# A change to a kernel

A Trainium2 kernel in Tile. Each change is traced through the code before it is run; then its result is given, and at the end why.

## The inputs

From the reference program:

~~~python
D_MODEL = 2048
BATCH = 1
SEQ = 256
DEPTH = 1
GRID_W = 64
GM_GROUPS = 8
GM_HEAD = 128
GM_WIDTH = GM_GROUPS * GM_HEAD
CHUNK = 128
NA_HEADS = 16
NA_HEAD_DIM = 64
NA_WIDTH = NA_HEADS * NA_HEAD_DIM
NA_KR = 8
NA_KC = 16
N_BRANCH = 2
IN_COLS = 2 * GM_WIDTH + 3 * NA_WIDTH + N_BRANCH * D_MODEL
D_FF = 5504
CONV_W = 3
RMS_EPS = 1e-6
LN_EPS = 1e-5
NEG_INF = -1e30
kernel_name = "hybrid_gmlp_natten_convffn_encoder"
_drawn_inputs = setup_inputs
def setup_inputs(seed: int = 0) -> dict:
    key = jax.random.key(seed)
    ks = jax.random.split(key, 17)
    f32 = jnp.float32
    n = lambda k, s: jax.random.normal(k, s, f32)
    return {
        "x": n(ks[0], (BATCH, SEQ, D_MODEL)),
        "norm_mix": 1.0 + 0.1 * n(ks[1], (DEPTH, D_MODEL)),
        "w_in": n(ks[2], (DEPTH, D_MODEL, IN_COLS)) * D_MODEL ** -0.5,
        "gm_ln_g": 1.0 + 0.1 * n(ks[3], (DEPTH, GM_WIDTH)),
        "gm_ln_b": 0.01 * n(ks[4], (DEPTH, GM_WIDTH)),
        "gm_w_s": n(ks[5], (DEPTH, GM_GROUPS, CHUNK, CHUNK)) * CHUNK ** -0.5,
        "gm_b_s": 1.0 + 0.1 * n(ks[6], (DEPTH, GM_GROUPS, CHUNK)),
        "na_rpb": 0.5 * n(ks[7], (DEPTH, NA_HEADS, 2 * NA_KR - 1, 2 * NA_KC - 1)),
        "w_branch": n(ks[8], (DEPTH, GM_WIDTH + NA_WIDTH, D_MODEL)) * GM_WIDTH ** -0.5,
        "w_out": n(ks[9], (DEPTH, D_MODEL, D_MODEL)) * D_MODEL ** -0.5,
        "norm_ffn": 1.0 + 0.1 * n(ks[10], (DEPTH, D_MODEL)),
        "w_up": n(ks[11], (DEPTH, D_MODEL, 2 * D_FF)) * D_MODEL ** -0.5,
        "conv_k": n(ks[12], (DEPTH, CONV_W, 2 * D_FF)) * CONV_W ** -0.5,
        "conv_b": 0.01 * n(ks[13], (DEPTH, 2 * D_FF)),
        "w_down": n(ks[14], (DEPTH, D_FF, D_MODEL)) * D_FF ** -0.5,
        "norm_final": 1.0 + 0.1 * n(ks[15], (D_MODEL,)),
    }
def setup_inputs(seed=0):
    import zlib
    import numpy as np
    out = dict(_drawn_inputs(seed))
    spreads = {}
    factors = {'gm_ln_b': 8.0, 'conv_b': 8.0}
    for name, (base, spread) in spreads.items():
        noise = np.random.default_rng([zlib.crc32(name.encode()), seed]).standard_normal(out[name].shape)
        drawn = base * np.exp(spread * noise) if base else spread * noise
        out[name] = __import__('jax').numpy.asarray(drawn.astype(out[name].dtype))
    for name, factor in factors.items():
        out[name] = (out[name] * factor).astype(out[name].dtype)
    return out
~~~

## The kernel

This version passes the check below. Parts that the changes do not touch are left out, as marked.

~~~python
from contextlib import ExitStack
import concourse.bass as bass
import concourse.tile as tile
from concourse import mybir
from concourse._compat import with_exitstack
from concourse.masks import make_identity
F32 = mybir.dt.float32
F32R = mybir.dt.float32r
AF = mybir.ActivationFunctionType
OP = mybir.AluOpType
AX = mybir.AxisListType
PSUM = bass.MemoryType.PSUM
T = 256
D = 2048
NT = T // 128
KD = D // 128
GMW = 1024
GMG = 8
HEADS = 16
NAW = 1024
DFF = 5504
NF = DFF // 128
IN_COLS = 2 * GMW + 3 * NAW + 2 * D
U0, V0, Q0, K0, VA0, GA0, GB0 = 0, 1024, 2048, 3072, 4096, 5120, 7168
RPB_R, RPB_C = 15, 31
NEG = -1e30
ROWS = T // 64
NBLK = 4
WIN = 32
WIN0 = (0, 8, 24, 32)
UNION = 40
HPG = 4
RUN = (ROWS - 1) * RPB_C + WIN
RMS_EPS = 1e-6
LN_EPS = 1e-5
LOAD_AHEAD = 5
SPLIT_AHEAD = 3
WAKE = 17
V_QUADS, V_ORDER = ((5, 6), (0, 1, 6, 7, 8, 9, 10, 11, 12, 13, 2, 3, 4, 5, 14, 15))
VA_QUADS, VA_ORDER = ((2, 4, 6), (6, 7, 0, 1, 2, 3, 10, 11, 4, 5, 14, 15, 12, 13, 8, 9))
X_TURN = ((0, 0), (3, 1), (1, 2), (4, 2), (5, 3), (2, 4), (6, 6), (7, 9))
SPLIT_TO = (3, 4, 4, 7, 8, 8, 11, 12, 12)
STATS_AT, NORM_AT, LN_AT, LATE_AT, ATTN_AT = ((7, 8, 10, 11, 13, 14, 15, 16), 17, 31, 33, 2)
LOAD_ROWS, LOAD_WS, LOAD_LN, LOAD_LATE = ((8, 11, 14, 17), 30, (24, 26, 28), 20)
GELU_AT = (21, 18)
X_SUMS = ((1, 3, 4), (2, 6, 9), (6, 18, 19))
GATE_PAIRS = (2, 4, 6)
GATE_QUADS = ((2, 4, 6), (1, 3, 5))
GATE_ORDER = (tuple(range(16)), (0, 1, 4, 5, 2, 3, 8, 9, 6, 7, 12, 13, 10, 11, 14, 15))
OUT_PAIRS = (3, 5)
OUT_QUADS = ((3, 5), (1, 3))
OUT_ORDER = (tuple(range(16)), (0, 1, 6, 7, 2, 3, 10, 11, 4, 5, 8, 9, 12, 13, 14, 15))
TURN_X2 = (13, 1)
Y_GAP = 224
DOWN_PAIRS = (3, 5, 7, 9, 10, 12, 14, 16, 17, 19)
DOWN_QUADS = (DOWN_PAIRS, (2, 4, 6, 8, 9, 11, 13, 14, 16, 18))
@with_exitstack
def trunk_kernel(ctx, tc, x, x_t, vecs, w_in, ln_g, ln_b, w_st, b_s, rpb, w_branch, w_out, w_up, w_down,
# ... lines 59 to 61 left out
    def pool(name, side="left", bufs=1, space=None):
        kw = {} if space is None else {"space": space}
        st = ExitStack()
        p = st.enter_context(tc.tile_pool(name=name, bufs=bufs, side=side, reuse_waits="tile", **kw))
        return p, st
    def keep(name, side="left", bufs=1, space=None):
        p, st = pool(name, side, bufs, space)
        ctx.push(st)
        return p
    psum = keep("psum", bufs=8, space=PSUM)
    const = keep("const")
    wpool = keep("weights")
    tmp = keep("tmp")
    hpool = keep("hT")
    ypool, y_st = pool("yT", "right")
    junk = tmp.tile([128, 512], F32, name="junk")
    def bank():
        return psum.tile([128, 512], F32, name="bank")
    pieces = []
    def plan(src, row0, nk, blocks):
        first = len(pieces)
        for k in range(0, nk, 2):
            pieces.append((src, row0 + k * 128, min(2, nk - k), blocks, 128 * src.shape[-1]))
        return first
    def plan_wide(src, row0, order, c0):
        first = len(pieces)
        for k in order:
            pieces.append((src, row0 + k * 128, 2, (c0, 512, 1, 0), 512))
        return first
    raw, split_t = {}, {}
    whole, units = {}, {}
    n_loaded = [0]
    n_split = [0]
    def load_to(n):
        while n_loaded[0] < min(n, len(pieces)):
# ... lines 97 to 102 left out
            w = wpool.tile([128, 2, 512], F32, name="wraw", bufs=LOAD_AHEAD)
# ... lines 104 to 107 left out
            elif nb == 1:
                nc.sync.dma_start(
                    w[:, :kn, :cn],
                    bass.AP(tensor=src.tensor, offset=src.offset + r0 * ld + c0,
                            ap=[[ld, 128], [step, kn], [1, cn]]))
            else:
                for b in range(nb):
                    nc.sync.dma_start(
                        w[:, :kn, b * cn:(b + 1) * cn],
                        bass.AP(tensor=src.tensor, offset=src.offset + r0 * ld + c0 + b * cs,
                                ap=[[ld, 128], [step, kn], [1, cn]]))
            raw[i] = w
            if i in whole:
                whole[i] = w
    def split_to(n):
        while n_split[0] < min(n, len(pieces)):
# ... lines 124 to 127 left out
            h = wpool.tile([128, 2, 512], F32R, name="whi", bufs=SPLIT_AHEAD + 1)
            l = wpool.tile([128, 2, 512], F32R, name="wlo", bufs=SPLIT_AHEAD + 1)
            m = cn * nb
            def part(k):
                nc.scalar.activation(h[:, k, :m], w[:, k, :m], AF.Copy)
                nc.vector.tensor_sub(l[:, k, :m], w[:, k, :m], h[:, k, :m].bitcast(F32))
# ... lines 134 to 147 left out
    def at(i, f):
        tasks.setdefault(i, []).append(f)
    cur = [0]
    def run_tasks(i):
        while tasks.get(i):
            tasks[i].pop(0)()
    def begin(i):
        cur[0] = i
        load_to(i + LOAD_AHEAD)
        if i < len(SPLIT_TO):
            run_tasks(i)
            split_to(SPLIT_TO[i])
        else:
            split_to(i + SPLIT_AHEAD + 1)
            run_tasks(i)
    def natural(src, row0, nk, c0, cn, acts, done):
        n0 = plan(src, row0, nk, (c0, cn, 1, 0))
        return ("nat", n0, nk, cn, acts, done)
    def stationary(src, row0, nk, c0, cn, nb, cs, acts, done):
        n0 = plan(src, row0, nk, (c0, cn, nb, cs))
        return ("ws", n0, nk, cn * nb, acts, done)
    def spread_products(g, ps, i, h, l):
        kind, n0, nk, m, acts, done = g
        k0 = 2 * (i - n0)
        def high(k):
            for b, p in enumerate(ps):
                nc.tensor.matmul(p, h[:, k - k0, b * 128:(b + 1) * 128], acts(k), start=k == 0, stop=k == nk - 1)
        def low(k):
            for b, p in enumerate(ps):
                nc.tensor.matmul(p[:, :T], l[:, k - k0, b * 128:(b + 1) * 128], acts(k)[:, 0, :],
                                 start=False, stop=False)
# ... lines 179 to 188 left out
    def products(g, ps, i, b, h, l):
        kind, n0, nk, m, acts, done = g
        k0 = 2 * (i - n0)
        for kk in range(min(2, nk - k0)):
# ... lines 193 to 199 left out
            nc.tensor.matmul(p, xl, h[:, kk, :m], start=False, stop=False)
            nc.tensor.matmul(p, xh, l[:, kk, :m], start=False, stop=sp)
    lows = []
    def run_group(g, by_block=0):
        kind, n0, nk, m, acts, done = g
        nblk = NT if kind == "nat" else m // 128
        n1 = n0 + (nk + 1) // 2
        ps = None
        for i in range(n0, n1 - by_block):
            begin(i)
            h, l = split_t.pop(i)
# ... lines 211 to 215 left out
            for b in range(nblk):
                products(g, ps, i, b, h, l)
        if not by_block:
            done(ps, n1)
            return
        for b in range(nblk):
            for i in range(n1 - by_block, n1):
                if b == 0:
                    begin(i)
                products(g, ps, i, b, *split_t[i])
            done(ps, b)
    def wide(src, row0, order, c0, acts, quads, room, done, sums=None, odd=None, stored=None, split_room=None):
        n0 = plan_wide(src, row0, order, c0)
        boxes = {}
        for n, q in enumerate(quads):
            i = n0 + 2 * q
            own = odd if odd and n % 2 else split_room or room
            whole[i] = whole[i + 1] = None
            units[i], units[i + 1] = 1, 2
            b = boxes[q] = {}
            if stored:
                b["acts"] = {}
                at(i - 4, lambda b=b, k=order[2 * q]: stored(k // 2, b["acts"]))
            else:
                b["acts"] = sums[order[2 * q]]
            at(i - 3, lambda i=i, b=b: weight_sums(i, b, room))
            at(i - 2, lambda b=b, own=own: weight_sums_split(b, own))
        return ("wide", n0, order, acts, quads, boxes, done)
    def sum_acts_at(i, j, box, pair, room, name, early=False):
        at(i, lambda: act_sums(pair(), box, room, early))
        at(j, lambda: act_sums_split(box, room, name))
    def triple(p, x, h, l, st, sp):
        xh, xl = x
        nc.tensor.matmul(p, xh, h, start=st, stop=False)
        nc.tensor.matmul(p, xl, h, start=False, stop=False)
        nc.tensor.matmul(p, xh, l, start=False, stop=sp)
    def act_blocks(w, a11, a21, a12, a22):
        s3, n1, p2, s4 = (w[:, n * 128:(n + 1) * 128] for n in range(4))
        nc.vector.tensor_sub(s3, a11, a21)
        nc.vector.tensor_sub(n1, a22, a21)
        nc.vector.tensor_add(p2, n1, a11)
        nc.vector.tensor_sub(s4, a12, p2)
    def act_sums(a, box, room, early):
        w = room("f", F32)
        f = w[:, 0].rearrange("p (k t) -> p k t", k=2)
        if early:
            for kk in range(2):
                nc.scalar.activation(f[:, kk], xr[:, 2 * a + kk], AF.Copy, scale=gmix[:, 2 * a + kk:2 * a + kk + 1])
        else:
            nc.vector.tensor_add(f, a[:, :, 0, :].bitcast(F32), a[:, :, 1, :].bitcast(F32))
        act_blocks(w[:, 1], *(f[:, k, t * 128:(t + 1) * 128] for k in range(2) for t in range(2)))
        box["w"] = w
    def act_sums_split(box, room, name):
        w = box.pop("w")
        o = room(name, F32R)
        nc.scalar.activation(o[:, 0], w[:, 1], AF.Copy)
        nc.vector.tensor_sub(o[:, 1], w[:, 1], o[:, 0].bitcast(F32))
        box["s"] = sums_of(o)
    def sums_of(o):
        return [(o[:, 0, n * 128:(n + 1) * 128], o[:, 1, n * 128:(n + 1) * 128]) for n in range(4)]
    def weight_sums(i, box, room):
        r0, r1 = whole.pop(i), whole.pop(i + 1)
        t13, t24 = room("t13", F32), room("t24", F32)
        nc.vector.tensor_add(t13[:, 0], r0[:, 0], r0[:, 1])
        nc.vector.tensor_add(t24[:, 1], t13[:, 0], r1[:, 1])
        nc.vector.tensor_add(t13[:, 1], r0[:, 1], r1[:, 1])
        nc.vector.tensor_add(t24[:, 0], r1[:, 0], t24[:, 1])
        box["w"] = (t13, t24)
    def weight_sums_split(box, room):
        u = []
        for name, t in zip(("13", "24"), box.pop("w")):
            h, l = room("h" + name, F32R), room("l" + name, F32R)
            nc.scalar.activation(h, t, AF.Copy)
            nc.vector.tensor_sub(l, t, h.bitcast(F32))
            u.append((h, l))
        box["t"] = {1: [x[:, 0] for x in u[0]], 3: [x[:, 1] for x in u[0]],
                    2: [x[:, 1] for x in u[1]], 4: [x[:, 0] for x in u[1]]}
    def run_wide(g, tail=0):
        kind, n0, order, acts, quads, boxes, done = g
        n1 = n0 + len(order)
        P = C = None
        def x_of(k, t):
            a = acts(k)
            return a[:, 0, t * 128:(t + 1) * 128], a[:, 1, t * 128:(t + 1) * 128]
        def plain(i, t, c):
            h, l = split_t[i]
            triple(C[t][c], x_of(order[i - n0], t), h[:, c], l[:, c], i == n0, i == n1 - 1)
        for i in range(n0, n1 - tail):
            begin(i)
            q, r = divmod(i - n0, 2)
            if C is None:
                c = [bank() for _ in range(4)]
                C = [c[:2], c[2:]]
            if q not in quads:
                for t, c in ((0, 0), (0, 1), (1, 0), (1, 1)) if i > 1 else ((0, 0), (1, 0), (0, 1), (1, 1)):
                    plain(i, t, c)
                split_t.pop(i)
                continue
            st, sp = q == quads[0], q == quads[-1]
            k, k1 = order[2 * q:2 * q + 2]
            if r == 0:
                if st:
                    P = [bank() for _ in range(4)]
                (h0, l0), (h1, l1) = split_t[i], split_t[i + 1]
                triple(P[0], x_of(k, 0), h0[:, 0], l0[:, 0], st, sp)
                triple(C[0][0], x_of(k1, 0), h1[:, 0], l1[:, 0], False, False)
                triple(C[0][1], boxes[q]["acts"]["s"][3], h1[:, 1], l1[:, 1], False, False)
                split_t.pop(i)
                split_t.pop(i + 1)
                continue
            S, W = boxes[q]["acts"]["s"], boxes[q]["t"]
            triple(P[1], S[1], *W[1], st, sp)
            triple(P[3], S[0], *W[3], st, sp)
            triple(P[2], S[2], *W[2], st, sp)
            triple(C[1][0], x_of(k1, 1), *W[4], False, False)
            if sp:
                done[0](P, i)
        if not tail:
            done[1](C, n1)
            return
        for t in range(NT):
            for c in range(2):
                for i in range(n1 - tail, n1):
                    if t == 0 and c == 0:
                        begin(i)
                    plain(i, t, c)
                done[1](C, t, c)
    def finish_tasks():
        i = cur[0] + 1
        while any(tasks.values()):
            run_tasks(i)
            i += 1
    ident = const.tile([128, 128], F32)
    make_identity(nc, ident)
    xin, xin_st = pool("xin")
    xs = xin.tile([128, NT, D], F32)
    xr = xin.tile([128, KD, T], F32, name="xr")
    def load_x(c0, n):
        nc.sync.dma_start(xs[:, :, c0:c0 + n],
                          bass.AP(tensor=x.tensor, offset=x.offset + c0, ap=[[D, 128], [128 * D, NT], [1, n]]))
    def load_xt(k, n, queue=None):
        (queue or nc.sync).dma_start(xr[:, k:k + n], x_t[:, k:k + n])
    gmix = const.tile([128, KD], F32)
    gffn = const.tile([128, KD], F32)
    ck = const.tile([128, 4, 2 * NF], F32)
    nc.scalar.dma_start(gmix, vecs[:, 0:KD])
    load_xt(1, 1, nc.scalar)
    def load_late():
        nc.sync.dma_start(gffn, vecs[:, KD:2 * KD])
        nc.sync.dma_start(ck.rearrange("p a b -> p (a b)"), vecs[:, 2 * KD:])
    def load_ws():
        nc.sync.dma_start(gm_pool["wsT"], w_st)
    one = const.tile([128, 1], F32)
    nc.vector.memset(one, 1.0)
    def sqrt_ready():
        nc.scalar.activation(one, one, AF.Sqrt)
    sqrt_ready()
    wake = bank()
    def keep_awake(n):
        for _ in range(n):
            nc.tensor.transpose(wake[:, :128], ident, ident)
    keep_awake(WAKE)
    def rstd(name, ssum, n, eps):
        w = ssum.shape[-1]
        a = const.tile([128, w], F32, name=name + "_a")
        r = const.tile([128, w], F32, name=name + "_r")
        s = const.tile([128, w], F32, name=name + "_s")
        nc.vector.tensor_scalar(a, ssum, 1.0 / n, float(eps), op0=OP.mult, op1=OP.add)
        nc.scalar.activation(s, a, AF.Sqrt)
        nc.vector.reciprocal(r, s)
        nc.vector.tensor_mul(s, r, r)
        nc.vector.tensor_mul(s, s, a)
        nc.vector.tensor_scalar(s, s, -0.5, 1.5, op0=OP.mult, op1=OP.add)
        nc.vector.tensor_mul(r, r, s)
        return r
    def bcast_cols(r):
        rb = const.tile([128, T], F32, name="rb")
        p = bank()
        for t in range(NT):
            nc.tensor.matmul(p[:, t * 128:(t + 1) * 128], r[:, t:t + 1].to_broadcast([128, 128]), ident,
                             start=True, stop=True)
        nc.scalar.activation(rb, p[:, :T], AF.Copy)
        return rb
    def split_pair(p, dsts, gs):
        for kk in range(2):
            nc.scalar.activation(dsts[kk][:, 0, :], p[:, kk * T:(kk + 1) * T], AF.Copy,
                                 scale=1.0 if gs is None else gs[:, kk:kk + 1])
        for kk in range(2):
            hi, lo, v = dsts[kk][:, 0, :].bitcast(F32), dsts[kk][:, 1, :], p[:, kk * T:(kk + 1) * T]
            if gs is None:
                nc.vector.tensor_sub(lo, v, hi)
            else:
                nc.vector.scalar_tensor_tensor(lo, v, gs[:, kk:kk + 1], hi, op0=OP.mult, op1=OP.subtract)
    def split_plain(p, dst):
        nc.scalar.activation(dst[:, 0, :], p, AF.Copy)
        nc.vector.tensor_sub(dst[:, 1, :], p, dst[:, 0, :].bitcast(F32))
    def new_pair(p, name):
        t = p.tile([128, 2, 2, T], F32R, name=name)
        pair_of[p, name] = t
        return [t[:, kk] for kk in range(2)]
# ... lines 416 to 418 left out
    x_pairs = [pair_of[hpool, f"h{c}"] for c in range(KD // 2)]
    def x_split(k):
        a, g = xT[k], gmix[:, k:k + 1]
        nc.scalar.activation(a[:, 0, :], xr[:, k], AF.Copy, scale=g)
        nc.vector.scalar_tensor_tensor(a[:, 1, :], xr[:, k], g, a[:, 0, :].bitcast(F32), op0=OP.mult, op1=OP.subtract)
    def x_chunk(c):
        for k in (2 * c, 2 * c + 1):
            x_split(k)
    yT = []
    first_rooms = ("t13", "t24", "h13", "h24", "l13", "l24", "s0", "s1", "s2")
    def first_room(name, dt):
        return ypool.tile([128, 2, 512], dt, name=f"y{first_rooms.index('t13' if name == 'f' else name)}")
    def open_y():
        for k in range(KD // 2):
            yT.extend(new_pair(ypool, f"y{k}"))
        ypool.tile([128, Y_GAP // 4], F32, name="gap")
# ... lines 435 to 437 left out
    def post_sums(P, x, spare):
        p1, p5, p6, p7 = P
        (x11, x12), (x21, x22) = x
        nc.scalar.activation(x11, p1, AF.Copy)
        nc.vector.tensor_sub(spare, x11, p6)
        nc.vector.tensor_add(x12, p5, spare)
        nc.vector.tensor_add(x21, p7, spare)
        nc.vector.tensor_add(x22, p5, x21)
    def add_sums(ps, x):
        for t in range(NT):
            for c in range(2):
                (nc.vector.tensor_sub if c else nc.vector.tensor_add)(x[t][c], ps[t][c], x[t][c])
    def ev_v_sums(P, i):
        def go():
            v = gm_pool["v"] = [gm_pool["p"].tile([128, GMW], F32, name=f"vg{t}") for t in range(NT)]
            gm_pool["v4"] = [[v[t][:, c * 512:(c + 1) * 512] for c in range(2)] for t in range(NT)]
            post_sums(P, gm_pool["v4"], junk)
        at(i + 1, go)
    def ev_v(ps, i):
        add_sums(ps, gm_pool["v4"])
        su = gm_pool["sum"] = const.tile([128, NT], F32, name="vsum")
        def gelu(t):
            v = gm_pool["v"][t]
            nc.scalar.activation(v, v, AF.Gelu_apprx_tanh, scale=st1["r"][:, t:t + 1], accum_out=su[:, t:t + 1])
        for t in range(NT):
            at(GELU_AT[t], lambda t=t: gelu(t))
        at(LN_AT, ln_stats)
    def ln_stats():
        i = cur[0]
        nm = const.tile([128, NT], F32, name="nmu")
        s2 = const.tile([128, NT], F32, name="vs2")
        s4 = const.tile([128, NT, 2], F32, name="vs4")
        nr = const.tile([128, NT], F32, name="nmr")
        su = gm_pool["sum"]
        nc.vector.tensor_scalar(nm, su, -1.0 / GMW, None, op0=OP.mult)
        box = {}
        def squares(t):
            for c in range(2):
                nc.scalar.activation(junk, gm_pool["v"][t][:, c * 512:(c + 1) * 512], AF.Square,
                                     bias=nm[:, t:t + 1], accum_out=s4[:, t, c:c + 1])
        def scale():
            nc.vector.tensor_add(s2, s4[:, :, 0], s4[:, :, 1])
            box["r"] = rstd("ln", s2, GMW, LN_EPS)
            nc.vector.tensor_mul(nr, nm, box["r"])
        def normal(t):
            v = gm_pool["v"][t]
            nc.scalar.activation(v, v, AF.Identity, scale=box["r"][:, t:t + 1], bias=nr[:, t:t + 1])
        def affine(t):
            v = gm_pool["v"][t]
            nc.vector.tensor_mul(v, v, gm_pool["g"])
            nc.vector.tensor_add(v, v, gm_pool["b"])
# ... lines 489 to 494 left out
    def ev_u(j):
        def done(ps, i):
            G = gm_pool["p"]
            if j == 0:
                gm_pool["u"] = [G.tile([128, T], F32, name=f"u{b}") for b in range(8)]
# ... lines 500 to 502 left out
            def act():
                for b in range(4):
                    nc.scalar.activation(gm_pool["u"][j * 4 + b], us[b], AF.Gelu_apprx_tanh)
# ... lines 506 to 509 left out
    def combine(ps):
        outs = []
        bs = []
        for p in ps:
            t = tmp.tile([128, T], F32, name="tb", bufs=3)
            nc.scalar.activation(t, p[:, T:], AF.Copy)
            a = tmp.tile([128, T], F32, name="ta", bufs=6)
            nc.vector.tensor_add(a, p[:, :T], t)
            outs.append(a)
        return outs
    def mix(g):
        p = bank()
        for t in range(NT):
            nc.tensor.matmul(p[:, t * 128:(t + 1) * 128], gm_pool["v"][t][:, g * 128:(g + 1) * 128],
                             gm_pool["wsT"][:, g, :], start=True, stop=True)
        y = gm_pool["p"].tile([128, T], F32, name="ya", bufs=1)
        for t in range(NT):
            nc.vector.tensor_add(y[:, t * 128:(t + 1) * 128], p[:, t * 128:(t + 1) * 128], gm_pool["bs"][:, g, :])
        nc.vector.tensor_mul(y, y, gm_pool["u"][g])
        split_plain(y, yT[g])
    at_pool = {}
    def ev_va_sums(P, i):
        def go():
            va = at_pool["va"] = [first_room(n, F32) for n in ("t13", "t24")]
            at_pool["va4"] = [[v[:, c] for c in range(2)] for v in va]
            post_sums(P, at_pool["va4"], junk)
        at(i + 1, go)
# ... lines 537 to 539 left out
        def scale():
            for t in range(NT):
                nc.scalar.activation(va[t], va[t], AF.Copy, scale=st1["r"][:, t:t + 1])
        def windows(r):
            for b in range(NBLK):
                c0 = (r % 2) * 64 + WIN0[b]
                nc.gpsimd.dma_start(at_pool["v"][r * WIN:(r + 1) * WIN, b, :],
                                    va[r // 2][c0:c0 + WIN].rearrange("p a b -> p (a b)"))
# ... lines 548 to 551 left out
    def in_blocks(t):
        return t.rearrange("p (r b c) -> p b c r", r=ROWS, b=NBLK)[:, :, ::-1, ::-1]
    def packed(t):
        return t.rearrange("p (b c r) -> p b c r", b=NBLK, r=ROWS)
    def ev_qk(j):
        def done(ps, i):
            a = combine(ps)
            rows_of = (slice(0, 64), slice(64, 128))
            def spread(b):
                A = at_pool["p"]
                q, k, hp = a[b], a[2 + b], 2 * j + b
                KL = at_pool["kl"]
                nc.vector.tensor_mul(q, q, st1["rb"])
                nc.vector.tensor_mul(k, k, st1["rb"])
                Q, K = [], []
                for s in range(2):
                    own, oth = rows_of[s], rows_of[1 - s]
                    qs = A.tile([128, T], F32R, name=f"qs{s}")
                    ks = A.tile([128, T], F32R, name=f"ks{s}")
# ... lines 571 to 582 left out
    def bias_start(i, g):
        A = at_pool["p"]
        runs = []
        def load(b, r):
            t, half = divmod(b, 2)
            if b % 2 == 0 and r == 0:
                runs.append(A.tile([128, HPG, 128], F32, name=f"run{t}"))
            nc.gpsimd.dma_start(
                runs[t][half * 64 + r:half * 64 + 64:ROWS, :, :RUN],
                bass.AP(tensor=rpb.tensor,
                        offset=rpb.offset + (g * HPG * RPB_R + ROWS + r) * RPB_C + WIN0[b] - 16 * b,
                        ap=[[1, 16], [RPB_R * RPB_C, HPG], [1, RUN]]))
# ... lines 595 to 603 left out
            def select(dst, src, n, side):
                sign, base, k0, k1 = side
                nc.gpsimd.affine_select(out=dst[:, :, k0:k1], in_=src[:, :, k0:k1] if src is dst else src,
                                        pattern=[[0, n], [4 * sign, k1 - k0]], compare_op=OP.is_ge, fill=NEG,
                                        base=base + 4 * sign * k0, channel_multiplier=sign)
# ... lines 609 to 615 left out
        def mask(t):
            if t == 0:
                at_pool["bias", g] = A.tile([128, NT, HPG, 128], F32, name="bias")
            for b in (2 * t, 2 * t + 1):
                keep_window(b)
# ... lines 621 to 624 left out
    def attend(hp, i):
        A = at_pool["p"]
        box = {}
        def scores():
            Q, K, KL = at_pool.pop(("qk", hp))
# ... lines 630 to 637 left out
            sc = A.tile([128, 2, NT, 128], F32, name="sc", bufs=2)
# ... lines 639 to 647 left out
            mx = const.tile([128, 2, NT], F32, name="mx", bufs=2)
            sm = const.tile([128, 2, NT], F32, name="sm", bufs=2)
# ... lines 650 to 653 left out
        def soft():
            sc, mx, sm = box["p"], box["mx"], box["sm"]
            for s in range(2):
                for t in range(NT):
                    nc.scalar.activation(sc[:, s, t, :], sc[:, s, t, :], AF.Exp, bias=mx[:, s, t:t + 1],
                                         accum_out=sm[:, s, t:t + 1])
            nc.vector.reciprocal(sm, sm)
        def weigh():
            sc, sm = box["p"], box["sm"]
            for s in range(2):
                for t in range(NT):
                    nc.vector.tensor_scalar(sc[:, s, t, :], sc[:, s, t, :], sm[:, s, t:t + 1], None, op0=OP.mult)
        def turn():
            sc = box["p"]
            pT = A.tile([128, 2, NT, 128], F32, name="pT", bufs=1)
            pp = bank()
            for s in range(2):
                for t in range(NT):
                    c = (s * NT + t) * 128
                    nc.tensor.transpose(pp[:, c:c + 128], sc[:, s, t, :], ident)
            nc.scalar.activation(pT.rearrange("p a b c -> p (a b c)"), pp, AF.Copy)
            box["pT"] = pT
        def apply():
            pT = box["pT"]
            pp = bank()
            for b in range(NBLK):
# ... lines 680 to 694 left out
    def gate_tile(br):
        mg["t", br] = mg["p"].tile([128, NT, 1024], F32, name=f"g{br}")
    def ev_gate(br, j):
        def done(ps, i):
            if j == 0:
                gate_tile(br)
            g = mg[br, j] = mg["t", br][:, :, j * 512:(j + 1) * 512]
            for t in range(NT):
                nc.scalar.activation(g[:, t, :], ps[t], AF.Sigmoid, scale=st1["r"][:, t:t + 1])
        return done
    def ev_gate_sums(br):
        def done(P, i):
            def go():
                gate_tile(br)
                mg["x", br] = [[mg["t", br][:, t, c * 512:(c + 1) * 512] for c in range(2)] for t in range(NT)]
                post_sums(P, mg["x", br], junk)
            at(i + 1, go)
        return done
    def ev_gate_wide(br):
        def done(ps, i):
            g = mg["t", br]
            add_sums(ps, mg["x", br])
            def sigmoid():
                for t in range(NT):
                    nc.scalar.activation(g[:, t, :], g[:, t, :], AF.Sigmoid, scale=st1["r"][:, t:t + 1])
            at(i + 1, sigmoid)
            for c in range(2):
                mg[br, 2 + c] = g[:, :, c * 512:(c + 1) * 512]
        return done
    def ev_branch(br, j):
        def done(ps, i):
            g = mg[br, j]
            for t in range(NT):
                nc.vector.tensor_mul(g[:, t, :], ps[t], g[:, t, :])
            if br == 1:
                for t in range(NT):
                    nc.vector.tensor_add(g[:, t, :], g[:, t, :], mg[0, j][:, t, :])
                at(i + 2, lambda: turn_m(j))
        return done
    def open_m(half):
        p, mg["m_st", half] = pool(f"mT{half}")
        for c in range(half * 4, half * 4 + 4):
            mg["mT"] += new_pair(p, f"m{c}")
            mg["pairs"].append(pair_of[p, f"m{c}"])
    mg["mT"], mg["pairs"] = [], []
    def turn_m(j):
        if j == 2:
            open_m(1)
        g = mg[1, j]
        for k2 in range(2):
            p = bank()
            for kk in range(2):
                c = k2 * 2 + kk
                for t in range(NT):
                    nc.tensor.transpose(p[:, kk * T + t * 128:kk * T + (t + 1) * 128],
                                        g[:, t, c * 128:(c + 1) * 128], ident)
            k = j * 4 + k2 * 2
            split_pair(p, mg["mT"][k:k + 2], None)
    rs = {}
    def ev_sums(j, room):
        def done(P, i):
            x2 = rs["x2"]
            p1, p5, p6, p7 = P
            x11, x12, x21, x22 = (x2[:, t, c * 512:(c + 1) * 512] for t in range(2) for c in (j, j + 1))
            m = {}
            def first_half():
                ab, cd = room("t13", F32), room("t24", F32)
                m["v"], m["u3"], m["w"] = cd[:, 0], cd[:, 1], ab[:, 0]
                nc.scalar.activation(ab[:, 0], p1, AF.Copy)
                nc.vector.tensor_add(x11, p1, x11)
                nc.vector.tensor_sub(ab[:, 1], ab[:, 0], p6)
                nc.vector.tensor_add(m["v"], p5, ab[:, 1])
                nc.vector.tensor_add(m["u3"], p7, ab[:, 1])
                nc.vector.tensor_add(m["w"], p5, m["u3"])
            def second_half():
                nc.vector.tensor_sub(x12, x12, m["v"])
                nc.vector.tensor_add(x21, x21, m["u3"])
                nc.vector.tensor_sub(x22, x22, m["w"])
            at(i + 1, first_half)
            at(i + 2, second_half)
        return done
    def load_residual(j):
        nc.gpsimd.dma_start(rs["x2"][:, :, j * 512:(j + 1) * 512],
                            bass.AP(tensor=x.tensor, offset=x.offset + j * 512,
                                    ap=[[D, 128], [128 * D, NT], [1, 512]]))
    def ev_out(g):
        def done(ps, i):
            x2 = rs["x2"]
            for t in range(NT):
                for c in range(2):
                    v = x2[:, t, (2 * g + c) * 512:(2 * g + c + 1) * 512]
                    nc.vector.tensor_add(v, ps[t][c], v)
            def squares(j):
                for t in range(NT):
                    nc.scalar.activation(junk, x2[:, t, j * 512:(j + 1) * 512], AF.Square,
                                         accum_out=rs["ss"][:, t, j:j + 1])
            for c in range(2):
                at(i + TURN_X2[g] + c, lambda j=2 * g + c: turn_x2(j))
                at(i + 3 + c, lambda j=2 * g + c: squares(j))
            if g == 1:
                at(i + 5, norm2)
        return done
    def norm2():
        s = const.tile([128, NT], F32, name="ss2")
        nc.vector.tensor_reduce(s, rs["ss"], axis=AX.X, op=OP.add)
        r = rstd("n2", s, D, RMS_EPS)
        at(cur[0] + 3, lambda: rs.__setitem__("rb", bcast_cols(r)))
    def turn_x2(j):
        x2 = rs["x2"]
        for k2 in range(2):
            p = bank()
            for kk in range(2):
                c = j * 4 + k2 * 2 + kk
                for t in range(NT):
                    nc.tensor.transpose(p[:, kk * T + t * 128:kk * T + (t + 1) * 128],
                                        x2[:, t, c * 128:(c + 1) * 128], ident)
            k = j * 4 + k2 * 2
            rs["h", k], rs["h", k + 1] = new_pair(hpool, f"h{k // 2}")
            split_pair(p, (rs["h", k], rs["h", k + 1]), gffn[:, k:k + 2])
    ff = {}
    def ev_up(f0, nb):
        def done(ps, i):
# ... lines 817 to 819 left out
            for p in ps:
                t = tmp.tile([128, T], F32, name="tb", bufs=3)
                nc.scalar.activation(t, p[:, T:], AF.Copy)
                u = tmp.tile([128, T], F32, name="ta", bufs=6)
                nc.vector.tensor_add(u, p[:, :T], t)
                a.append(u)
            def conv(b):
                c = []
                for u, ch in ((a[b], f0 + b), (a[n + b], NF + f0 + b)):
                    nc.vector.tensor_mul(u, u, rs["rb"])
                    v = ff["p"].tile([128, T], F32, name="tc", bufs=4)
# ... lines 831 to 838 left out
            def gate(b, g, v):
                nc.scalar.activation(g, g, AF.Silu)
                nc.vector.tensor_mul(g, g, v)
                at(cur[0] + 1, lambda: split_plain(g, ff["a"][f0 + b]))
                own[b] = g
                if b and f0 // 2 in ff["kept"]:
                    at(cur[0] + 2, sums)
                    at(cur[0] + 3, sums_split)
            def sums():
                own["w"] = ff["more"].tile([128, 512], F32, name="sw")
                act_blocks(own["w"], *(own[k][:, t * 128:(t + 1) * 128] for k in range(2) for t in range(2)))
            def sums_split():
                o = ff["more"].tile([128, 2, 512], F32R, name="so")
                split_plain(own["w"], o)
                nc.gpsimd.dma_start(ff["kept"][f0 // 2], o.bitcast(F32))
# ... lines 854 to 858 left out
    def add_down(p, t, j):
        x2 = rs["x2"]
        c = slice(j * 512, (j + 1) * 512)
        nc.vector.tensor_add(x2[:, t, c], p, x2[:, t, c])
    def square_columns(t, j):
        nc.scalar.activation(junk, rs["x2"][:, t, j * 512:(j + 1) * 512], AF.Square,
                             accum_out=fin["ss"][:, t, j:j + 1])
    def scale_columns(t, j):
        c = rs["x2"][:, t, j * 512:(j + 1) * 512]
        nc.vector.tensor_mul(c, c, fin["g", j])
# ... lines 869 to 872 left out
        def squares(j):
            for t in range(NT):
                square_columns(t, j)
        def columns(j):
            for t in range(NT):
                scale_columns(t, j)
            at(cur[0] + 3, fin["load"])
# ... lines 880 to 882 left out
    def finish_start():
        fin["part"] = const.tile([128, NT], F32, name="part")
        nc.vector.tensor_reduce(fin["part"], fin["ss"][:, :, 0:2], axis=AX.X, op=OP.add)
        nc.vector.tensor_scalar(fin["part"], fin["part"], 1.0 / D, RMS_EPS, op0=OP.mult, op1=OP.add)
    def finish(ps, t, c):
        x2 = rs["x2"]
        add_down(ps[t][c], t, 2 + c)
        square_columns(t, 2 + c)
        if c == 0:
            fin["y", t] = hpool.tile([128, 2, 512], F32, name=f"h{t}")
# ... lines 893 to 898 left out
        a, r, q, e, pt, both = (const.tile([128, 1], F32, name=f"{n}3{t}") for n in "arqepb")
        nc.vector.tensor_scalar(pt, fin["ss"][:, t, 2:3], 1.0 / D, fin["part"][:, t:t + 1], op0=OP.mult, op1=OP.add)
        nc.vector.tensor_scalar(a, fin["ss"][:, t, 3:4], 1.0 / D, pt, op0=OP.mult, op1=OP.add)
        nc.scalar.activation(q, a, AF.Sqrt)
        nc.vector.reciprocal(r, q)
        nc.vector.scalar_tensor_tensor(e, r, r, a, op0=OP.mult, op1=OP.mult)
        nc.vector.tensor_scalar(e, e, -0.5, 1.5, op0=OP.mult, op1=OP.add)
        def write():
            on_act = (3,) if t else (1, 3)
            cuts = (0, 256, 768, 1024, 1536, 2048)
            for n in (0, 1, 2, 3, 4):
                v = x2[:, t, cuts[n]:cuts[n + 1]]
                u = y[:, n - 3] if n > 2 else v
                if n in on_act:
                    nc.scalar.activation(v, u, AF.Copy, scale=both)
                else:
                    nc.vector.tensor_scalar(v, u, r, e, op0=OP.mult, op1=OP.mult)
                if n == 0:
                    nc.vector.tensor_mul(both, r, e)
            for n in (0, 1, 2, 3, 4):
                (nc.scalar if n == 3 else nc.sync).dma_start(out[0, t * 128:(t + 1) * 128, cuts[n]:cuts[n + 1]],
                                                             x2[:, t, cuts[n]:cuts[n + 1]])
        if t:
            write()
        else:
            fin["out"] = write
    w_in2 = w_in[0]
# ... lines 926 to 928 left out
    def sums_room(name, dt):
        return s_room["p"].tile([128, 2, 512], dt, name=name)
    def odd_room(name, dt):
        return s_room["odd"].tile([128, 2, 512], dt, name=name)
    first_sums = {2 * q: {} for q, _, _ in X_SUMS}
    g_v = wide(w_in2, 0, V_ORDER, V0, xt, V_QUADS, first_room, (ev_v_sums, ev_v), first_sums,
               odd_room)
    g_va = wide(w_in2, 0, VA_ORDER, VA0, xt, VA_QUADS, first_room, (ev_va_sums, ev_va), first_sums)
    for n, (q, i, j) in enumerate(X_SUMS):
        sum_acts_at(i, j, first_sums[2 * q], lambda q=q: q,
                    lambda name, dt, i=i: first_room("s2" if name == "f" and i < 9 else name, dt), f"s{n}", True)
    g_u = [stationary(w_in2, 0, KD, U0 + j * 512, 512, 1, 0, xt, ev_u(j)) for j in range(2)]
    def g_qk(j):
        return stationary(w_in2, 0, KD, Q0 + j * 256, 256, 2, K0 - Q0, xt, ev_qk(j))
    def g_gate(br, j):
        return natural(w_in2, 0, KD, (GA0, GB0)[br] + j * 512, 512, xt, ev_gate(br, j))
    def g_branch(br, j):
        return natural(w_br, br * 1024, 8, j * 512, 512, lambda k: yT[br * 8 + k], ev_branch(br, j))
    g_at = [g_qk(0), g_gate(0, 0), g_qk(1), g_gate(1, 0), g_qk(2), g_gate(0, 1), g_qk(3), g_gate(1, 1),
            g_branch(0, 0), g_branch(0, 1)]
    g_m = [g_branch(1, 0), g_branch(1, 1)]
    x_sums, m_sums = ({2 * q: {} for q in qs} for qs in (GATE_PAIRS, OUT_PAIRS))
    g_gw = [wide(w_in2, 0, GATE_ORDER[br], (GA0, GB0)[br] + 1024, xt, GATE_QUADS[br], sums_room,
                 (ev_gate_sums(br), ev_gate_wide(br)), x_sums) for br in range(2)]
    g_m2 = [g_branch(br, j) for j in (2, 3) for br in range(2)]
    g_o = [wide(w_o, 0, OUT_ORDER[g], g * 1024, lambda k: mg["mT"][k], OUT_QUADS[g], sums_room,
                (ev_sums(2 * g, sums_room), ev_out(g)), m_sums) for g in range(2)]
    for n, q in enumerate(GATE_PAIRS):
        i = g_gw[0][1] - 3 + 3 * n
        sum_acts_at(i, i + 1, x_sums[2 * q], lambda q=q: x_pairs[q], sums_room, f"s{n}")
    for n, q in enumerate(OUT_PAIRS):
        i = g_o[0][1] + 3 + 3 * n
        sum_acts_at(i, i + 1, m_sums[2 * q], lambda q=q: mg["pairs"][q], sums_room, f"s{n}")
    g_up = []
    for f in range(0, NF, 2):
        nb = min(2, NF - f)
        g_up.append(stationary(w_u, 0, KD, f * 128, nb * 128, 2, DFF, lambda k: rs["h", k], ev_up(f, nb)))
    h_room = {n: f"h{i}" for i, n in enumerate(("t13", "t24", "h13", "h24", "l13", "l24", "s0", "s1"))}
    def down_room(name, dt):
        return hpool.tile([128, 2, 512], dt, name=h_room[name])
    def both_rooms(name, dt):
        n = ff[name] = ff.get(name, -1) + 1
        return (ff["twice"] if n % 2 else hpool).tile([128, 2, 512], dt, name=h_room[name])
    def stored(pair, box):
        n = ff["turn"] = ff.get("turn", -1) + 1
        o = down_room(f"s{n % 2}", F32R)
        nc.gpsimd.dma_start(o.bitcast(F32), ff["kept"][pair])
        box["s"] = sums_of(o)
    def down_order(g):
        free = [p for p in range(NF // 2) if p not in DOWN_PAIRS]
        kept = list(DOWN_PAIRS)
        pairs = [(kept if q in DOWN_QUADS[g] else free).pop(0) for q in range(NF // 2)]
        return tuple(2 * p + kk for p in pairs for kk in range(2)) + (NF - 1,)
    g_dn = [wide(w_d, 0, down_order(g), g * 1024, lambda k: ff["a"][k], DOWN_QUADS[g], down_room,
                 (ev_sums(2 * g, down_room), ev_down if g == 0 else finish), stored=stored, split_room=both_rooms) for g in range(2)]
    dram = keep("dram", space=bass.MemoryType.DRAM)
    ff["kept"] = {p: dram.tile([128, 2, 512], F32, name=f"sums{p}") for p in DOWN_PAIRS}
    preload[0] = [lambda: load_xt(0, 1)]
    for n, (c, _) in enumerate(X_TURN[1:]):
        preload[n + 2] = [lambda c=c: load_xt(2 * c, 2)]
    for n, i in enumerate(LOAD_ROWS):
        preload.setdefault(i, []).append(lambda n=n: load_x(512 * n, 512))
    at(0, lambda: x_split(0))
    at(0, lambda: split_to(1))
    for c, i in X_TURN[1:]:
        at(i, lambda c=c: x_chunk(c))
    xsq = const.tile([128, NT, 4], F32)
    def x_stats(c, t):
        nc.scalar.activation(junk, xs[:, t, c * 512:(c + 1) * 512], AF.Square, accum_out=xsq[:, t, c:c + 1])
    def x_norm():
        s = const.tile([128, NT], F32, name="ss1")
        nc.vector.tensor_reduce(s, xsq, axis=AX.X, op=OP.add)
        r = rstd("n1", s, D, RMS_EPS)
        st1["r"] = r
    for n, i in enumerate(STATS_AT):
        at(i, lambda n=n: x_stats(*divmod(n, 2)))
    at(NORM_AT, x_norm)
# ... lines 1006 to 1008 left out
    gm_pool["wsT"] = G.tile([128, GMG, 128], F32, name="wsT")
    gm_pool["g"] = G.tile([128, GMW], F32, name="lng")
    gm_pool["b"] = G.tile([128, GMW], F32, name="lnb")
    gm_pool["bs"] = G.tile([128, GMG, 128], F32, name="bsb")
    preload[LOAD_WS] = [load_ws]
    for n, (dst, src) in enumerate(((gm_pool["g"], ln_g), (gm_pool["b"], ln_b),
                                    (gm_pool["bs"].rearrange("p a b -> p (a b)"), b_s))):
        preload[LOAD_LN[n]] = [lambda dst=dst, src=src: nc.sync.dma_start(
            dst, bass.AP(tensor=src.tensor, offset=src.offset, ap=[[0, 128], [1, GMW]]))]
    preload.setdefault(LOAD_LATE, []).append(load_late)
    def open_attn():
        xin_st.close()
        A, at_pool["st"] = pool("attn")
        at_pool["p"] = A
        at_pool["kl"] = [A.tile([128, T], F32R, name=f"kl{s}") for s in range(2)]
        for s in range(2):
            nc.gpsimd.memset(at_pool["kl"][s][(1 - s) * 64:(2 - s) * 64].bitcast(F32), 0.0)
        at_pool["v"] = A.tile([128, NBLK, NAW], F32, name="vw")
        bias_start(g_u[1][1] + 2, 0)
# ... lines 1028 to 1044 left out
    for g in g_m[1:]:
        run_group(g)
    for g in g_gw:
        run_wide(g)
    s_st.close()
    for g in g_m2:
        run_group(g)
    rs["ss"] = const.tile([128, NT, 4], F32, name="ss_2")
    def open_x2():
        mg_st.close()
        y_st.close()
        xp, xp_st = pool("x2", "right")
        ctx.push(xp_st)
        rs["x2"] = xp.tile([128, NT, D], F32, name="x2")
        s_room["p"], s_room["st"] = pool("sums")
        for j in range(4):
            load_residual(j)
# ... lines 1062 to 1069 left out
    ff["ap"] = [fa.tile([128, min(2, NF - k), 2, T], F32R, name=f"a{k // 2}") for k in range(0, NF, 2)]
# ... lines 1071 to 1073 left out
    def open_conv():
        ff["p"], fc["st"] = pool("conv", "right")
# ... lines 1076 to 1078 left out
    def open_twice():
        more_st.close()
        ff["twice"], twice_st = pool("twice")
        ctx.push(twice_st)
    at(g_dn[0][1] + 3, open_twice)
    def open_fin():
        fc["st"].close()
        fin["p"], fin_st = pool("fin", "right")
        ctx.push(fin_st)
        for _ in range(2):
            load_fin()
    fin["ss"] = const.tile([128, NT, 4], F32, name="ss_3")
    at(g_dn[0][1] + 6, open_fin)
    def load_fin():
        j = fin["next"] = fin.get("next", -1) + 1
        fin["g", j] = fin["p"].tile([128, 512], F32, name="gfin", bufs=2)
        nc.gpsimd.dma_start(fin["g", j], bass.AP(tensor=norm_final.tensor, offset=norm_final.offset + j * 512,
                                                 ap=[[0, 128], [1, 512]]))
# ... lines 1097 to 1102 left out
_INS = ['x', 'x_t', 'vecs', 'w_in', 'gm_ln_g', 'gm_ln_b', 'w_st', 'gm_b_s', 'na_rpb', 'w_branch', 'w_out', 'w_up',
        'w_down', 'norm_final']
_OUTS = [((1, 256, 2048), 'float32')]
def kernel(**inputs):
# ... lines 1107 to 1113 left out
    def columns(name):
        return _np.asarray(inputs[name]).reshape(-1, 128).T
# ... lines 1116 to 1119 left out
    for name in _INS:
        a = _np.ascontiguousarray(laid[name])
        arrays[f"in_{name}_dram"] = a
        args.append(nc.dram_tensor(f"in_{name}_dram", a.shape, _mybir.dt.from_np(a.dtype), kind="ExternalInput").ap())
    for i, (shape, dtype) in enumerate(_OUTS):
        dt = _mybir.dt.from_np(_np.dtype(dtype))
        args.append(nc.dram_tensor(f"out_{i}_dram", shape, dt, kind="ExternalOutput").ap())
# ... lines 1127 to 1132 left out
~~~

## The check

Each version is built for the chip and then run in the instruction-level simulator with its race detector on. The run must end, and the outputs must be finite and agree with the reference within bounds. A version can fail by a data race, a semaphore race, a deadlock, NaN or inf, wrong values, a read of memory that it has not written, or a refusal by the build. The simulator fills memory that was never written with NaN and refuses most reads of bytes that still belong to an earlier tile. Tile gives a tile its slot at its first write; tiles of one tag take their slots in the order in which the code first writes them, while other ready work may be reordered; a deadlock over slots is found when the kernel is built. The race detector takes semaphore waits and drains, with what follows from them, as order. Queue order serves between TensorE's matmuls and transposes, except in the row-tile case below; on another engine it does not order a compute instruction's write after an earlier compute instruction's read, whatever the distance. It also counts as data races, when nothing orders them, two engines on one PSUM bank and 32-partition quadrant, reads included; two matmuls from different row tiles of one tiling mode into one bank and quadrant; and two Pool instructions in which different Q7 cores both read or both write the same 16 partitions, the cores being counted from each operand's start partition. A wait on an engine's compute instruction covers its earlier compute instructions. Most reads of SBUF or PSUM bytes last written under another tensor's name are refused, padding included.

## Change 1, to the kernel above

~~~diff
--- before.py
+++ after.py
@@ -44,9 +44,10 @@
 LOAD_ROWS, LOAD_WS, LOAD_LN, LOAD_LATE = ((8, 11, 14, 17), 30, (24, 26, 28), 20)
 GELU_AT = (21, 18)
 X_SUMS = ((1, 3, 4), (2, 6, 9), (6, 18, 19))
-GATE_PAIRS = (2, 4, 6)
-GATE_QUADS = ((2, 4, 6), (1, 3, 5))
-GATE_ORDER = (tuple(range(16)), (0, 1, 4, 5, 2, 3, 8, 9, 6, 7, 12, 13, 10, 11, 14, 15))
+GATE_KEPT, GATE_MADE = (1, 2, 6), 4
+GATE_QUADS = ((0, 2, 4, 6), (1, 3, 5))
+GATE_ORDER = ((2, 3, 0, 1, 4, 5, 6, 7, 12, 13, 10, 11, 8, 9, 14, 15), (0, 1, 2, 3, 6, 7, 4, 5, 10, 11, 12, 13, 8, 9, 14, 15))
+KEEP_AT = (22, 25, 29)
 OUT_PAIRS = (3, 5)
 OUT_QUADS = ((3, 5), (1, 3))
 OUT_ORDER = (tuple(range(16)), (0, 1, 6, 7, 2, 3, 10, 11, 4, 5, 8, 9, 12, 13, 14, 15))
@@ -270,7 +271,7 @@
         o = room(name, F32R)
         nc.scalar.activation(o[:, 0], w[:, 1], AF.Copy)
         nc.vector.tensor_sub(o[:, 1], w[:, 1], o[:, 0].bitcast(F32))
-        box["s"] = sums_of(o)
+        box["s"], box["tile"] = sums_of(o), o
     def sums_of(o):
         return [(o[:, 0, n * 128:(n + 1) * 128], o[:, 1, n * 128:(n + 1) * 128]) for n in range(4)]
     def weight_sums(i, box, room):
@@ -729,7 +730,7 @@
             if br == 1:
                 for t in range(NT):
                     nc.vector.tensor_add(g[:, t, :], g[:, t, :], mg[0, j][:, t, :])
-                at(i + 2, lambda: turn_m(j))
+                at(g_m2[0][1] + 3 if j == 1 else i + 2, lambda: turn_m(j))
         return done
     def open_m(half):
         p, mg["m_st", half] = pool(f"mT{half}")
@@ -947,15 +948,24 @@
     g_at = [g_qk(0), g_gate(0, 0), g_qk(1), g_gate(1, 0), g_qk(2), g_gate(0, 1), g_qk(3), g_gate(1, 1),
             g_branch(0, 0), g_branch(0, 1)]
     g_m = [g_branch(1, 0), g_branch(1, 1)]
-    x_sums, m_sums = ({2 * q: {} for q in qs} for qs in (GATE_PAIRS, OUT_PAIRS))
+    x_sums, m_sums = ({2 * q: {} for q in qs} for qs in (GATE_KEPT + (GATE_MADE,), OUT_PAIRS))
     g_gw = [wide(w_in2, 0, GATE_ORDER[br], (GA0, GB0)[br] + 1024, xt, GATE_QUADS[br], sums_room,
                  (ev_gate_sums(br), ev_gate_wide(br)), x_sums) for br in range(2)]
     g_m2 = [g_branch(br, j) for j in (2, 3) for br in range(2)]
     g_o = [wide(w_o, 0, OUT_ORDER[g], g * 1024, lambda k: mg["mT"][k], OUT_QUADS[g], sums_room,
                 (ev_sums(2 * g, sums_room), ev_out(g)), m_sums) for g in range(2)]
-    for n, q in enumerate(GATE_PAIRS):
-        i = g_gw[0][1] - 3 + 3 * n
-        sum_acts_at(i, i + 1, x_sums[2 * q], lambda q=q: x_pairs[q], sums_room, f"s{n}")
+    dram = keep("dram", space=bass.MemoryType.DRAM)
+    x_kept = {q: dram.tile([128, 2, 512], F32, name=f"xsums{q}") for q in GATE_KEPT}
+    def keep_sums(q):
+        nc.gpsimd.dma_start(x_kept[q], first_sums[2 * q]["tile"].bitcast(F32))
+    def kept_sums(n, q):
+        o = sums_room(f"s{n}", F32R)
+        nc.gpsimd.dma_start(o.bitcast(F32), x_kept[q])
+        x_sums[2 * q]["s"] = sums_of(o)
+    for n, q in enumerate(GATE_KEPT):
+        at(KEEP_AT[n], lambda q=q: keep_sums(q))
+        at(g_gw[0][1] - 4 + n, lambda n=n, q=q: kept_sums(n, q))
+    sum_acts_at(g_gw[0][1] - 1, g_gw[0][1] + 1, x_sums[2 * GATE_MADE], lambda: x_pairs[GATE_MADE], sums_room, "s3")
     for n, q in enumerate(OUT_PAIRS):
         i = g_o[0][1] + 3 + 3 * n
         sum_acts_at(i, i + 1, m_sums[2 * q], lambda q=q: mg["pairs"][q], sums_room, f"s{n}")
@@ -981,7 +991,6 @@
         return tuple(2 * p + kk for p in pairs for kk in range(2)) + (NF - 1,)
     g_dn = [wide(w_d, 0, down_order(g), g * 1024, lambda k: ff["a"][k], DOWN_QUADS[g], down_room,
                  (ev_sums(2 * g, down_room), ev_down if g == 0 else finish), stored=stored, split_room=both_rooms) for g in range(2)]
-    dram = keep("dram", space=bass.MemoryType.DRAM)
     ff["kept"] = {p: dram.tile([128, 2, 512], F32, name=f"sums{p}") for p in DOWN_PAIRS}
     preload[0] = [lambda: load_xt(0, 1)]
     for n, (c, _) in enumerate(X_TURN[1:]):
~~~

### Trace

1. The diff, hunk by hunk.
 - Constants: `GATE_PAIRS` becomes `GATE_KEPT, GATE_MADE = (1, 2, 6), 4`. `GATE_QUADS[0]` gains quad 0, both `GATE_ORDER` rows change, and `KEEP_AT` is new.
 - `act_sums_split`: the box also keeps the tile `o`.
 - `ev_branch`: for j = 1, `turn_m` moves from `i + 2` to `g_m2[0][1] + 3`. It touches gate tile `g1`, two banks and tiles m2 and m3.
 - Group setup: the DRAM pool is created earlier, with tiles `xsums1`, `xsums2`, `xsums6`. `keep_sums` and `kept_sums` replace three `sum_acts_at` calls, and pair 4 is made into `s3`.
 - The later `keep("dram")` is removed.

2. Do the box keys match the orders? Branch 0: `order[0]`, `order[4]`, `order[8]`, `order[12]` are 2, 4, 12, 8. Branch 1, quads 1, 3, 5: `order[2]`, `order[6]`, `order[10]` are 2, 4, 12. `x_sums` has keys 2, 4, 12, 8. Both rows are permutations of 0..15 with pairs adjacent, so the indices hold.

3. Are the kept sums written before they are saved? `X_SUMS` is `((1, 3, 4), (2, 6, 9), (6, 18, 19))`, so the tiles exist from ticks 4, 9 and 19. `KEEP_AT` is 22, 25, 29. The g_va group covers pieces 16 to 31, and its quad 6 uses pair 6 (the 12 in `VA_ORDER[12]`) at 28 and 29, so that tile is still live at 29. `act_sums_split` writes both halves of `o`, so the DMA reads written bytes. The values equal the old ones up to rounding, because the early form is `xr * gmix` and the old form summed the split of that product. Closed by those lines.

4. Are the DMAs legal? `o.bitcast(F32)` to a F32 DRAM tile from `nc.gpsimd` is the form `sums_split` uses, with no cast. The DRAM tile's write precedes its read in the code, so Tile tracks the dependence. No fault.

5. Is `s_room["p"]` open at `g_gw[0][1] - 4`? The line that first opens it is among the omitted lines before `for g in g_m[1:]`. This is not guessed at.

6. What does quad 0 do in `run_wide`? With `g_gw[0]` at tick G: at i = G, `C` gets four banks, q = 0 is in quads, `st` is true, and `P` gets four banks. `triple(P[0], ..., st, sp)` starts its bank. Then `triple(C[0][0], x_of(k1, 0), h1[:, 0], l1[:, 0], False, False)` runs with start False. So does `C[0][1]`, and at G+1 `C[1][0]`.

7. Does anything else start the C banks? The only start on C is in `plain`: `i == n0`. For branch 0, `plain` first runs at G+2, where that test is false. `C[1][1]` is first written there, also without start. In every earlier `wide` the first quad is at least 1, so `plain` at n0 started all four. Here no matmul on the four C banks has start set.

8. What follows? The Trainium skill's page on PSUM says that a matmul without `first_mm` adds where the written bit is set, and that bits persist until a `first_mm` in that bank. aside, some banks come from groups such as `g_m[1]`, whose matmuls wrote 512 columns, so the bits are set there. The C sums would add stale partial sums: refused as another tile's data, or wrong gates. This is a certain fault once the kernel runs.

9. Next, the moved `turn_m(1)`. It reads `g = mg[1, j]`, and `mg[1, 1]` is `mg["t", 1][:, :, 512:1024]`, a view of the first `g1` tile, set in `ev_gate(1, 1)`. `ev_gate_wide` sets only `mg[br, 2 + c]`, so the view stays that of the old tile.

10. When is the second `g1` tile made? `ev_gate_sums(1)` runs `gate_tile(br)` at i + 1 of the last quad. For branch 1, n0 = G+16 and quad 5 has r = 1 at G+27, so the tick is G+28. `post_sums` writes it there. `g_m2[0]` starts at G+32, so `turn_m(1)` comes at G+35. Before the change it came at about G+2, ahead of G+28.

11. Does the tag have a second slot? `mg["p"].tile([128, NT, 1024], F32, name=f"g{br}")` gives no `bufs`. The helper `pool` defaults to `bufs=1`, and every printed call of it leaves that default except `psum`. The call that makes `mg["p"]` is omitted. With one slot the new `g1` cannot be written until the old tile's last reader, the transposes of `turn_m(1)`, has run.

12. Could those transposes be scheduled early? They need banks, and banks of the tag `bank` are first written in code order. Before theirs come the eight of `g_gw[1]` (four P, four C) and the two of `g_m2[0]`, made at G+32.
 - The P banks are freed by `post_sums`, whose first line `nc.scalar.activation(x11, p1, AF.Copy)` writes the new `g1`. Its other lines use x11, or `spare` derived from it.
 - The C banks are freed by `add_sums(ps, mg["x", br])`, which needs those same blocks of the new `g1`.
 All eight banks are therefore held by readers waiting for the slot. `g_m2[0]` cannot get a bank, so neither can `turn_m(1)`. The cycle closes: new `g1` → old `g1` release → transposes → bank → P and C release → new `g1`.

13. Does `g0` have the same trouble? The old `g0` was last read by `ev_branch(1, 1)`, at the end of `g_m[1]`, by tick G. The new `g0` comes at G+14. No cycle there.

14. Other places. The tiles m2 and m3 come from `open_m(0)`'s pool and are first read by `g_o`, after G+35. `x_sums[8]` is made at G-1 and split at G+1, and it is used for quad 6 at G+12, so it is in time. `junk` use is unchanged.

15. Weighing. Two faults stand. The slot cycle on `g1` rests on the gate pool having the helper's default single buffer. It would be found when the kernel is built, so it comes before any simulated instruction. The missing start on C is fully printed, and would fail the run if the build got through, as a refused read or wrong values. A pass would need both to be untrue. The forecast is a deadlock over slots at the build.

Verdict before the run: it deadlocks (chance of passing: 3 in 100).

### Result

The version deadlocked.

~~~text
DeadlockException: Deadlock detected!
Tile g1_4688 (needed by I-4689, InstActivation from kernel.py::442) is waiting for a slot of tag 'g1' (without tag= or offset=, a tile's tag is its name) of pool 'merge' (bufs=1); all of that tag's slots are held by g1_2553.
Tile wraw_4785 (needed by I-4786, InstDMACopy from kernel.py::110) is waiting for a slot of tag 'wraw' (without tag= or offset=, a tile's tag is its name) of pool 'weights' (bufs=5); all of that tag's slots are held by wraw_4682, wraw_4706, wraw_4724, wraw_4742, wraw_4765.
If the tiles on a line above must be live at the same time, raise bufs= for their tag or give some of them another tag.
  line 1136, in kernel: with _tile.TileContext(nc) as tc:
~~~

## Trying a fix

Steps 9 to 12 found it: g1_4688 waits for g1_2553 (`bufs=1`) because the moved `turn_m(1)` sits behind the banks; wraw_4785 stalls behind it. The turn must come between G+14 and G+17, or else before the eight banks of `g_gw[0]` are all taken. Steps 6 to 8 found the missing start on C, mended here too.

~~~diff
--- before.py
+++ after.py
@@ -296,4 +296,9 @@
         n1 = n0 + len(order)
         P = C = None
+        begun = set()
+        def first(t, c):
+            new = (t, c) not in begun
+            begun.add((t, c))
+            return new
         def x_of(k, t):
             a = acts(k)
@@ -301,5 +306,5 @@
         def plain(i, t, c):
             h, l = split_t[i]
-            triple(C[t][c], x_of(order[i - n0], t), h[:, c], l[:, c], i == n0, i == n1 - 1)
+            triple(C[t][c], x_of(order[i - n0], t), h[:, c], l[:, c], first(t, c), i == n1 - 1)
         for i in range(n0, n1 - tail):
             begin(i)
@@ -320,6 +325,6 @@
                 (h0, l0), (h1, l1) = split_t[i], split_t[i + 1]
                 triple(P[0], x_of(k, 0), h0[:, 0], l0[:, 0], st, sp)
-                triple(C[0][0], x_of(k1, 0), h1[:, 0], l1[:, 0], False, False)
-                triple(C[0][1], boxes[q]["acts"]["s"][3], h1[:, 1], l1[:, 1], False, False)
+                triple(C[0][0], x_of(k1, 0), h1[:, 0], l1[:, 0], first(0, 0), False)
+                triple(C[0][1], boxes[q]["acts"]["s"][3], h1[:, 1], l1[:, 1], first(0, 1), False)
                 split_t.pop(i)
                 split_t.pop(i + 1)
@@ -329,5 +334,5 @@
             triple(P[3], S[0], *W[3], st, sp)
             triple(P[2], S[2], *W[2], st, sp)
-            triple(C[1][0], x_of(k1, 1), *W[4], False, False)
+            triple(C[1][0], x_of(k1, 1), *W[4], first(1, 0), False)
             if sp:
                 done[0](P, i)
@@ -731,5 +736,5 @@
                 for t in range(NT):
                     nc.vector.tensor_add(g[:, t, :], g[:, t, :], mg[0, j][:, t, :])
-                at(g_m2[0][1] + 3 if j == 1 else i + 2, lambda: turn_m(j))
+                at(g_gw[1][1] - 1 if j == 1 else i + 2, lambda: turn_m(j))
         return done
     def open_m(half):
~~~

At G+15 the turn follows `post_sums` of branch 0, which frees four P banks without needing `g1`, and it precedes the new `g1` at G+28. Each C bank now starts at its own first product; groups that begin with a plain piece keep their flags. The remaining risks are left-out tasks that take a bank from G on, SBUF room for `s3`, and a fault hidden behind the deadlock. None is visible, so a pass is likely. Chance of passing: 85 in 100.

The patched version passed the check.

The pass confirms that the patched version builds without the slot cycle and computes correctly; it was not run on a chip. The patch cures both faults, though neither cure was tested alone. It gives up 20 ticks of the turn's delay. "The turn must come between G+14 and G+17" is too narrow at its late end: at G+18 tasks still run before branch 1's P banks are first written. G+2 served before the change, when the first P bank was taken at G+4; with quad 0 the eight banks are taken from G on, and a turn at G+2 was not tried there.

## Why change 1 failed

One rule decides the result, and a second fault lay behind it. The check's statement says that tiles of one tag are first written in code order, so the moved turn waits behind the banks of `g_gw[1]` and `g_m2[0]`. The eight banks of `g_gw[1]` are freed only by readers that need the new `g1`, and its single slot waits for the turn. Before the change the turn stood at G+2, ahead of the new `g1`. The Trainium skill's page on PSUM gives the rule for the other fault: a matmul without `first_mm` adds wherever an earlier matmul left the written bit set. Before the change, `plain` at `i == n0` started every C bank, since no group's first quad was 0.

On a chip. The build stops while the instructions are being ordered, so no program exists and nothing reaches a chip.

The trace in hindsight. The forecast of a slot deadlock was right. Steps 10 to 12 decided it. Step 11 took the gate pool's buffering from the helper's default, the call being left out; the message confirms it. Step 5 stayed open on a left-out line; the patched version keeps `kept_sums` at the same ticks, from `g_gw[0][1] - 4`, and ran, so the pool is open there.

Step 7's claim about the earlier groups holds: `V_QUADS` and `VA_QUADS` begin at 5 and 2. Step 12 is inexact in one place: the last line of `post_sums` reads `x21`, which is neither `x11` nor `spare`; `x21` is made from `spare`, so the cycle stands.

The second fault, the missing start on branch 0's C banks, was never run alone, since the build stopped first. The patched version keeps quad 0 and gives the start to the first product on each C bank through `first(t, c)`.

To carry over. When a reader of a tile is moved later, compare its tick with the first write of the tile that has to take its slot, and check whether the moved reader needs slots, such as PSUM banks, that only that write's followers free. When a group may begin with another kind of piece, check that each accumulation bank still gets its start at its first matmul.
